# Semaphores for the input loads, and the order of the GpSimd stream's early work

A Trainium2 kernel in raw Bass, reviewed for correctness before it was run.

## The reference

~~~python
import numpy as np
import jax, jax.numpy as jnp
from jax import lax
D_MODEL = 2048
BATCH = 1
SEQ = 256
DEPTH = 1
CHUNK = 64
D_MIX = D_MODEL
D_A = D_MIX // 2
D_B = D_MIX // 4
D_C = D_MIX - D_A - D_B
CONV_A = 3
GMLP_BLOCK = 128
HEADS_B = 4
HEAD_DIM_B = D_B // HEADS_B
CONV_C = 31
D_IN = 3 * D_A + 2 * D_B + 2 * D_C
N_EXPERTS = 32
N_GROUPS = 8
EXPERTS_PER_GROUP = N_EXPERTS // N_GROUPS
TOP_K = 2
D_EXPERT = D_MODEL // 4
MOE_BLOCK = 256
LN_EPS = 1e-5
DEEPNORM_ALPHA = (2 * DEPTH) ** 0.25
DEEPNORM_BETA = (8 * DEPTH) ** -0.25
kernel_name = "hybrid_conv_gmlp_conformer_grouped_moe_deepnorm"
def layer_norm(x, g, b):
    xf = x.astype(jnp.float32)
    mu = jnp.mean(xf, axis=-1, keepdims=True)
    var = jnp.mean(jnp.square(xf - mu), axis=-1, keepdims=True)
    y = (xf - mu) * lax.rsqrt(var + LN_EPS) * g.astype(jnp.float32) + b.astype(jnp.float32)
    return y.astype(x.dtype)
def causal_dwconv(x, w):
    k, c = w.shape
    return lax.conv_general_dilated(
        x, w[:, None, :].astype(x.dtype), window_strides=(1,), padding=[(k - 1, 0)],
        dimension_numbers=("NWC", "WIO", "NWC"), feature_group_count=c)
def spatial_mask(dtype):
    pos = np.arange(GMLP_BLOCK) // CHUNK
    return jnp.asarray(pos[None, :] <= pos[:, None], dtype=dtype)
def hybrid_mixer(x, w_in, conv_a, gate_ws, gate_bs, ln_v_g, ln_v_b,
                 conv_c, conv_c_b, ln_c_g, ln_c_b, w_out):
    bsz, seq, _ = x.shape
    h = jnp.einsum("bsd,de->bse", x, w_in)
    cuts = [int(c) for c in np.cumsum([D_A, D_A, D_A, D_B, D_B, D_C])]
    b_gate, c_gate, xa, u, v, ca, cg = jnp.split(h, cuts, axis=-1)
    y_a = b_gate * causal_dwconv(c_gate * xa, conv_a)
    vn = layer_norm(v, ln_v_g, ln_v_b)
    vb = vn.reshape(bsz, seq // GMLP_BLOCK, GMLP_BLOCK, HEADS_B, HEAD_DIM_B)
    ws = gate_ws * spatial_mask(gate_ws.dtype)[None]
    z = jnp.einsum("hij,bnjhd->bnihd", ws, vb) + gate_bs.T[None, None, :, :, None]
    y_b = u * z.reshape(bsz, seq, D_B)
    glu = ca * jax.nn.sigmoid(cg)
    y_c = causal_dwconv(glu, conv_c) + conv_c_b
    y_c = jax.nn.silu(layer_norm(y_c, ln_c_g, ln_c_b))
    y = jnp.concatenate([y_a, y_b, y_c], axis=-1)
    return jnp.einsum("bse,ed->bsd", y, w_out)
def grouped_moe(x, w_router, b_router, w1, w3, w2):
    bsz, seq, d = x.shape
    xt = x.reshape(-1, d)
    t = xt.shape[0]
    s = jax.nn.sigmoid(jnp.einsum("td,de->te", xt.astype(jnp.float32),
                                  w_router.astype(jnp.float32)))
    sel = (s + b_router.astype(jnp.float32)).reshape(t, N_GROUPS, EXPERTS_PER_GROUP)
    group_score = lax.top_k(sel, TOP_K)[0].sum(-1)
    g_idx = jnp.argmax(group_score, axis=-1)
    cand = jnp.take_along_axis(sel, g_idx[:, None, None], axis=1)[:, 0]
    _, local = lax.top_k(cand, TOP_K)
    e_idx = g_idx[:, None] * EXPERTS_PER_GROUP + local
    s_sel = jnp.take_along_axis(s, e_idx, axis=1)
    gates = s_sel / jnp.sum(s_sel, axis=-1, keepdims=True)
    m = t * TOP_K
    flat_e = e_idx.reshape(m)
    flat_t = jnp.arange(m, dtype=jnp.int32) // TOP_K
    flat_g = gates.reshape(m)
    order = jnp.argsort(flat_e)
    se = flat_e[order]
    counts = jnp.bincount(flat_e, length=N_EXPERTS)
    padded = (counts + MOE_BLOCK - 1) // MOE_BLOCK * MOE_BLOCK
    pend = jnp.cumsum(padded)
    pstart = pend - padded
    start = jnp.cumsum(counts) - counts
    dest = pstart[se] + jnp.arange(m) - start[se]
    n_blocks = -(-m // MOE_BLOCK) + N_EXPERTS
    p = n_blocks * MOE_BLOCK
    slot_t = jnp.full((p,), t, jnp.int32).at[dest].set(flat_t[order])
    slot_g = jnp.zeros((p,), jnp.float32).at[dest].set(flat_g[order])
    blk_e = jnp.minimum(jnp.searchsorted(pend, jnp.arange(n_blocks) * MOE_BLOCK, side="right"),
                        N_EXPERTS - 1)
    x_pad = jnp.concatenate([xt, jnp.zeros((1, d), xt.dtype)], axis=0)
    def expert_block(args):
        tok, e = args
        xb = x_pad[tok]
        hb = jax.nn.silu(xb @ w1[e]) * (xb @ w3[e])
        return hb @ w2[e]
    y_slots = lax.map(expert_block, (slot_t.reshape(n_blocks, MOE_BLOCK), blk_e))
    y_slots = y_slots.reshape(p, d) * slot_g[:, None].astype(y_slots.dtype)
    y = jax.ops.segment_sum(y_slots, slot_t, num_segments=t + 1)[:t]
    return y.reshape(bsz, seq, d)
def setup_inputs(seed: int = 0) -> dict:
    key = jax.random.key(seed)
    ks = jax.random.split(key, 24)
    L, D, E, F = DEPTH, D_MODEL, N_EXPERTS, D_EXPERT
    nrm = lambda k, shape, scale: jax.random.normal(k, shape, jnp.float32) * scale
    return {
        "x": nrm(ks[0], (BATCH, SEQ, D), 1.0),
        "ln_in_g": 1.0 + nrm(ks[1], (D,), 0.02),
        "ln_in_b": nrm(ks[2], (D,), 0.02),
        "w_in": nrm(ks[3], (L, D, D_IN), D ** -0.5),
        "conv_a": nrm(ks[4], (L, CONV_A, D_A), CONV_A ** -0.5),
        "gate_ws": nrm(ks[5], (L, HEADS_B, GMLP_BLOCK, GMLP_BLOCK), GMLP_BLOCK ** -0.5),
        "gate_bs": 1.0 + nrm(ks[6], (L, HEADS_B, GMLP_BLOCK), 0.1),
        "ln_v_g": 1.0 + nrm(ks[7], (L, D_B), 0.02),
        "ln_v_b": nrm(ks[8], (L, D_B), 0.02),
        "conv_c": nrm(ks[9], (L, CONV_C, D_C), CONV_C ** -0.5),
        "conv_c_b": nrm(ks[10], (L, D_C), 0.02),
        "ln_c_g": 1.0 + nrm(ks[11], (L, D_C), 0.02),
        "ln_c_b": nrm(ks[12], (L, D_C), 0.02),
        "w_out": nrm(ks[13], (L, D_MIX, D), DEEPNORM_BETA * D_MIX ** -0.5),
        "ln1_g": 1.0 + nrm(ks[14], (L, D), 0.02),
        "ln1_b": nrm(ks[15], (L, D), 0.02),
        "w_router": nrm(ks[16], (D, E), D ** -0.5),
        "b_router": nrm(ks[17], (E,), 0.01),
        "w1": nrm(ks[18], (L, E, D, F), D ** -0.5),
        "w3": nrm(ks[19], (L, E, D, F), D ** -0.5),
        "w2": nrm(ks[20], (L, E, F, D), DEEPNORM_BETA * F ** -0.5),
        "ln2_g": 1.0 + nrm(ks[21], (L, D), 0.02),
        "ln2_b": nrm(ks[22], (L, D), 0.02),
    }
def reference(x, ln_in_g, ln_in_b, w_in, conv_a, gate_ws, gate_bs, ln_v_g, ln_v_b,
              conv_c, conv_c_b, ln_c_g, ln_c_b, w_out, ln1_g, ln1_b,
              w_router, b_router, w1, w3, w2, ln2_g, ln2_b):
    h = layer_norm(x, ln_in_g, ln_in_b)
    for l in range(DEPTH):
        mix = hybrid_mixer(h, w_in[l], conv_a[l], gate_ws[l], gate_bs[l], ln_v_g[l], ln_v_b[l],
                           conv_c[l], conv_c_b[l], ln_c_g[l], ln_c_b[l], w_out[l])
        h = layer_norm(DEEPNORM_ALPHA * h + mix, ln1_g[l], ln1_b[l])
        ffn = grouped_moe(h, w_router, b_router, w1[l], w3[l], w2[l])
        h = layer_norm(DEEPNORM_ALPHA * h + ffn, ln2_g[l], ln2_b[l])
    return h
_drawn_inputs = setup_inputs
def setup_inputs(seed=0):
    import zlib
    import numpy as np
    out = dict(_drawn_inputs(seed))
    spreads = {}
    factors = {'ln_v_g': 8.0,
     'ln_v_b': 14.447,
     'conv_c_b': 3.38,
     'ln_c_g': 13.762,
     'ln_c_b': 8.0,
     'ln2_g': 7.641,
     'ln2_b': 7.818}
    for name, (base, spread) in spreads.items():
        noise = np.random.default_rng([zlib.crc32(name.encode()), seed]).standard_normal(out[name].shape)
        drawn = base * np.exp(spread * noise) if base else spread * noise
        out[name] = __import__('jax').numpy.asarray(drawn.astype(out[name].dtype))
    for name, factor in factors.items():
        out[name] = (out[name] * factor).astype(out[name].dtype)
    return out
~~~

## The kernel before

This version failed with a semaphore race:

~~~text
SemaphoreRace: DVE (I-7611) waits for semaphore $104 x_loaded0 >= 16, which can be met by SP (I-63) (incremented it to 16) and also by SP (I-64) (incremented it to 32): on hardware the wait may pass after either.
~~~

Parts that the change does not touch are left out, as marked.

~~~python
from contextlib import ExitStack
import concourse.bass as bass
from concourse import mybir
P = 128
F32 = mybir.dt.float32
F32R = mybir.dt.float32r
I32 = mybir.dt.int32
ALU = mybir.AluOpType
ACT = mybir.ActivationFunctionType
AX_X = mybir.AxisListType.X
EPS = 1e-5
ALPHA = 2.0 ** 0.25
FAR = 1e30
def hybrid_layer(nc, x, ln_in_g, ln_in_b, w_in, conv_a, gate_ws, gate_bs, ln_v_g, ln_v_b,
                 conv_c, conv_c_b, ln_c_g, ln_c_b, w_out, ln1_g, ln1_b, w_router, b_router,
                 w1, w3, w2, ln2_g, ln2_b, out):
    _, SEQ, D = x.shape
    TT = SEQ // P
    KT = D // P
    TAPS_A, D_A = conv_a.shape[1:]
    TAPS_C, D_C = conv_c.shape[1:]
    HEADS = gate_ws.shape[1]
    BLK = gate_ws.shape[2]
    D_B = ln_v_g.shape[1]
    E = w_router.shape[1]
    FE = w1.shape[3]
    FT = FE // P
    CW = 512
    CT = CW // P
    NG, GE = 8, 4
    CAP = 64
    BLOCKS = SEQ // CAP
    PAIRS = E // 2
    NC = D // CW
    N_IN = w_in.shape[2] // CW
    N_OUT = NC
    N_MIX = N_IN + N_OUT
    STEP_UNITS = 12
    SLOTS = 8
    TWO = 2
    HALF = KT // 2
    SPLIT_FILLS = 31
    PLACES = SLOTS + 1
    COMBINED = (4, 2)
    HELD = (STEP_UNITS - 2, STEP_UNITS - 1)
    LATE_ROWS = 2
    ROW_A = TAPS_C + 3
    ROWS = ROW_A + 2 * TAPS_A
    PAD_A, PAD_C = TAPS_A - 1, TAPS_C - 1
    assert TT == 2 and BLK == P and D_A == 2 * CW and D_B == D_C == CW and HEADS == CT
    assert TWO * STEP_UNITS % SLOTS == 0 and PAIRS % TWO == 0
    UNIT = 4
    UNITS = KT // UNIT
    U_LEN = UNIT * CW
    UNIT_FLOATS = 2 * U_LEN
    assert UNIT_FLOATS == HALF * CW == TT * D
    N_UNITS = N_MIX * UNITS
    SPLITS = 3
    PRODUCTS = ((0, 0), (0, 1), (1, 0))
    GROUPS = KT // 4
    TURN_BANK = (0, 2, 3, 4, 1, 5, 6, 7)
# ... lines 62 to 66 left out
    N_FIRST = 4
    assert len(in_cols) == N_IN
    with ExitStack() as ctx:
        def sb(name, shape, dt=F32):
            return ctx.enter_context(nc.sbuf_tensor(name, shape, dt))
        def sem(name):
            return ctx.enter_context(nc.semaphore(name))
# ... lines 74 to 78 left out
        slot8 = sb("slot8", [P, UNIT_FLOATS])
        area_a = sb("area_a", [P, TT, D])
        area_b = sb("area_b", [P, TT, D])
        c_at = aligned()
# ... lines 83 to 86 left out
        psum = ctx.enter_context(nc.psum_tensor("psum", [P, 8, CW], F32))
# ... lines 88 to 93 left out
        APART = (c_at - low_at) // (4 * SEQ)
# ... lines 95 to 98 left out
        def raw_unit(u):
            u = u % UNITS
            return ring[:, u // 2, (u % 2) * U_LEN:(u % 2 + 1) * U_LEN].rearrange("p (k c) -> p k c", k=UNIT)
        flat_a = area_a[:].rearrange("p t d -> p (t d)")
        flat_g = area_g[:].rearrange("p t d -> p (t d)")
        def quarter(flat, n):
# ... lines 105 to 125 left out
        gain = sb("gain", [P, 2, KT])
        ident = sb("ident", [P, P])
        ones = sb("ones", [P, P])
        mean_w = sb("mean_w", [P, P])
        before = sb("before", [P, P])
        slot_no = sb("slot_no", [P, 2 * TT, CAP])
        group_key = sb("group_key", [P, TT, NG])
        table_scratch = sb("table_scratch", [P, 2])
        fold = sb("fold", [P, E])
        b_rt = sb("b_rt", [P, E])
        stats = sb("stats", [P, TT, NC, 6])
        mv = sb("mv", [P, TT, 2])
        rstd = sb("rstd", [P, TT, 4])
        v_stats = sb("v_stats", [P, TT, 6])
        c_rstd = sb("c_rstd", [P, 2, SEQ])
        rank = sb("rank", [P, TT, (BLOCKS + 1) * E])
        gate = sb("gate", [P, TT, (BLOCKS + 1) * E])
        one_hot = sb("one_hot", [P, 2, TT, 2 * CAP])
        one_hot_t = sb("one_hot_t", [P, TT, P], F32R)
        slot_gate = sb("slot_gate", [P, 1])
        overflow = sb("overflow", [P, 1], I32)
        flat_d = area_d[:].rearrange("p k s -> p (k s)")
        y_sb = flat_d[:, 0:NC * CW].rearrange("p (b d) -> p b d", b=NC)
        y_high, y_low = (nc.alloc_sbuf_tensor_at(f"y_{name}", [P, 2, CW], F32R, offset=d_at + 4 * 2 * CW * i)
                         for i, name in enumerate(("high", "low")))
        silu_h, hidden, hidden_2, rt_2 = (flat_d[:, n * CW:(n + 1) * CW] for n in (4, 5, 6, 7))
        hidden_t = hidden_2.rearrange("p (f s) -> p f s", f=FT)
        rt = rt_2.rearrange("p (n w) -> p n w", w=TT * E)
        router_w = sb("router_w", [P, 2 * KT * E])
        w_rt, w_scaled = (router_w[:, n * KT * E:(n + 1) * KT * E].rearrange("p (k e) -> p k e", k=KT)
                          for n in range(2))
        w_sums, logit_rows = (one_hot[:, 1, t, 0:2 * E].rearrange("p (r e) -> p r e", r=2) for t in range(2))
        logit_bias = one_hot[:, 0].rearrange("p t s -> p (t s)")[:, 0:TT * E]
        slots = [slot0[:], flat_g, ring[:, SLOTS - 3, :]] + [ring[:, i, :] for i in range(SLOTS - 3)] + [slot8[:]]
        rows_1 = router_w[0:2 * NC, 0:CW]
        logit_part = c_rstd[:, 0, :]
        last_rows_2 = router_w[0:2 * CT, KT * E:KT * E + P]
        last_gain = ln_chan[:].rearrange("p r k -> p (r k)")[:, 0:2 * CT]
        last_n, last_nt = (area_c[:].rearrange("p k s -> p (k s)")[:, i * TT * CW:(i + 1) * TT * CW].rearrange(
            "p (t c) -> p t c", t=TT) for i in range(2))
        LAST_COLS = slice((NC - 1) * CW, NC * CW)
        scaled_row = c_rstd[:].rearrange("p r s -> p (r s)")
        gathered = area_c[:].rearrange("p k s -> p (k s)")[:, 0:KT * P].rearrange("p (k s) -> p k s", k=KT)
        hidden_t_2 = area_c[:].rearrange("p k s -> p (k s)")[:, KT * P:KT * P + CW].rearrange("p (f s) -> p f s", f=FT)
        one_hot_t_2 = nc.alloc_sbuf_tensor_at("one_hot_t_2", [P, TT, P], F32R, offset=c_at + 4 * (KT * P + CW))
        s_brt = sem("router_shift_loaded")
        s_rt, s_g2, s_gain = sem("router_weights_loaded"), sem("ln2_rows_loaded"), sem("gain_loaded")
        s_x = [sem(f"x_loaded{t}") for t in range(TT)]
        s_small, s_ws, s_g, s_vrow, s_out = (
            sem(n) for n in ("rows_loaded", "ws_loaded", "ln_rows_loaded", "v_rows_loaded", "stored"))
        raw_loaded = [sem(f"raw_unit_loaded{i}") for i in range(UNITS)]
        s_ln, ln_turned, ln_chan_ready = sem("ln_rows_loaded_small"), sem("ln_rows_turned"), sem("ln_chan_ready")
        h_cm_ready = [sem(f"h_channel_major_ready{i}") for i in range(2)]
        in_low_pool = sem("in_low_pool_ready")
        loaded = [sem(f"expert_half_loaded{i}") for i in range(PLACES)]
        second_rows = [sem(f"late_second_quarters_loaded{i}") for i in range(3)]
        held_loaded = [sem(f"held_half_loaded{i}") for i in range(2)]
        loaded_again = [sem(f"expert_half_loaded_again{i}") for i in range(SLOTS)]
        s_wide, s_third, s_tail = ([sem(f"last_{name}_columns_loaded{f}") for f in range(FT)]
                                   for name in ("wide", "third", "fourth"))
        high_ready, low_ready = sem("high_ready"), sem("low_ready")
        first_high, first_low = sem("first_unit_high_half"), sem("first_unit_low_half")
        normed_pool = sem("last_input_half_normed")
        in_high, in_low = sem("in_high_ready"), sem("in_low_ready")
        consts = sem("consts_ready")
        units_done = sem("units_done")
        experts_done = sem("expert_units_done")
        drained = [sem(f"psum_drained{i}") for i in range(3)]
        extra_ready, extra_drained = sem("extra_ready"), sem("extra_drained")
        dve_step = sem("dve_step")
        var_ready, root_ready = sem("var_ready"), sem("root_ready")
        scale_ready, normed, stats_done = sem("norm_scale_ready"), sem("normed"), sem("stats_done")
        h0_ready, vn_ready, conv_c_step = sem("h0_ready"), sem("vn_ready"), sem("conv_c_step")
        z_ready, z_used, y_b_done = sem("z_ready"), sem("z_used"), sem("y_b_done")
        c_summed = sem("c_tiles_summed")
        c_mean, c_sq, c_var, c_varused, c_norm, yc_done = (
            sem(n) for n in ("c_mean_ready", "c_squares_ready", "c_var_ready", "c_var_used", "c_normed", "y_c_done"))
        wide_kept = sem("wide_high_part_kept")
        conv_step = sem("conv_a_step")
        x1_ready, rows_scaled = sem("scaled_x1_ready"), sem("ln1_rows_scaled")
        rows_spread, first_sums, s_rows = sem("ln1_rows_spread"), sem("first_tile_sums"), sem("ln1_rows_loaded")
        tile0_done, part_ready, part_kept = sem("first_tile_products_done"), sem("logit_part_ready"), sem("logit_part_kept")
        normed_late = sem("second_half_normed")
        half_summed = sem("first_two_chunks_summed")
        w_sums_ready, rows_summed, rows_kept = sem("w_sums_ready"), sem("rows_summed"), sem("rows_kept")
        r_turned, r_kept, logits_fixed = sem("sums_turned"), sem("sums_kept"), sem("logits_fixed")
        logits_ready, probs_ready, picks_ready, ranks_ready = (
            sem(n) for n in ("logits_ready", "probs_ready", "picks_ready", "ranks_ready"))
        flag_ready = sem("flag_ready")
        onehot_ready = sem("onehot_ready")
        slot_gates_ready, slot_gates_kept = sem("slot_gates_ready"), sem("slot_gates_kept")
        y_high_ready, gates_done = sem("y_high_ready"), sem("token_gates_ready")
        gather_ready, gather_drained = sem("gather_ready"), sem("gather_drained")
        silu_ready, hidden_ready = sem("silu_ready"), sem("hidden_ready")
        s_last_rows, tile0_combined, sums_kept = sem("last_gain_rows_loaded"), sem("last_tile0_combined"), sem("last_sums_kept")
# ... lines 221 to 223 left out
        ht_ready, ht_drained = sem("hidden_t_ready"), sem("hidden_t_drained")
        gt_ready, gt_drained = sem("onehot_t_ready"), sem("onehot_t_drained")
        y_ready, y_drained = sem("y_ready"), sem("y_drained")
        comb_ready, comb_added = sem("combined_ready"), sem("combined_added")
        y_out, first_added = sem("y_out"), sem("last_combined_first_tile_added")
        def slot_of(m):
            assert m not in HELD
            if m >= STEP_UNITS * PAIRS - 2 * SLOTS:
                return slot_of(m - SLOTS)
            return m % PLACES if m < HELD[0] else (m - 2) % PLACES
        LATE = STEP_UNITS * PAIRS - SLOTS - 2
        PRODUCTS_DONE = (STEP_UNITS - 1) * (PAIRS - 2) + 4 * UNITS + FT - 1
        def arrivals(m):
            return 16 * sum(2 if i < SPLIT_FILLS else 1
                            for i in range(m + 1) if i not in HELD and slot_of(i) == slot_of(m))
        SPREAD_BANK = 6
        ln2_slot = slots[slot_of(LATE + 4)]
        ln2_scale, ln2_shift = ln2_slot[:, 0:D], ln2_slot[:, D:2 * D]
        def quarter_of(m, r):
            if m == HELD[1]:
                return flat_a[:, r * D:(r + 1) * D]
            if m == HELD[0]:
                return (flat_d[:, 0:D], area_c[:].rearrange("p k s -> p (k s)")[:, KT * P:KT * P + D])[r]
            return slots[slot_of(m)][:, r * D:(r + 1) * D]
        def chunk_psum(n):
            assert n not in WIDE
            b = 6 if n == 4 else 2 * (n % 3)
            return psum[:, b:b + 2, :]
        WIDE = {3: 0, 5: 0, 6: 4, 7: 0}
        def wide_psum(n):
            banks = psum[:, WIDE[n]:WIDE[n] + CT, :]
            return banks[:, :, 0:SEQ], banks[:, :, SEQ:2 * SEQ]
        def channel_psum(n):
            return chunk_psum(n).rearrange("p b (c s) -> p (b c) s", s=SEQ)
        def spread(row):
            return row.partition_broadcast(P)
        def group_of(g, t):
            half, r = divmod(g, 2)
            rows_of = area_a[:, t, half * D // 2:(half + 1) * D // 2].rearrange("p (s k) -> p k s", s=P)
            return (area_b[:, t, g * CW:(g + 1) * CW].rearrange("p (k s) -> p k s", k=UNIT),
                    rows_of[:, r * UNIT:(r + 1) * UNIT])
        block = ctx.enter_context(nc.Block())
        @block.sync
        def _(sp):
            for t in range(TT):
                for h in range(2):
                    cols = slice(h * D // 2, (h + 1) * D // 2)
                    sp.dma_start(area_a[:, t, cols], x[0, t * P:(t + 1) * P, cols]).then_inc(s_x[t], 16)
            for r, src in enumerate((ln_in_g, ln_in_b)):
                sp.dma_start(ln_rows[r * KT:(r + 1) * KT, :], src.rearrange("(k p) -> k p", p=P)).then_inc(s_ln, 16)
            def half_matrix(j, pair):
                part, i = divmod(j, 2)
                return (w1, w3, w2)[part // 2][0, 2 * pair + i].rearrange("(h p r) d -> h p (r d)", h=2, p=P)[part % 2]
            def load_small():
                sp.dma_start(rows[0:TAPS_C, :], conv_c[0]).then_inc(s_small, 16)
                for r, src in enumerate((conv_c_b, ln_c_g, ln_c_b)):
                    sp.dma_start(rows[TAPS_C + r:TAPS_C + r + 1, :], src).then_inc(s_small, 16)
                for h in range(2):
                    sp.dma_start(rows[ROW_A + h * TAPS_A:ROW_A + (h + 1) * TAPS_A, :],
                                 conv_a[0][:, h * CW:(h + 1) * CW]).then_inc(s_small, 16)
                sp.dma_start(ws_raw[:], gate_ws[0].rearrange("h i j -> i h j")).then_inc(s_ws, 16)
                sp.dma_start(b_rt[:], spread(b_router)).then_inc(s_brt, 16)
                sp.dma_start(w_rt, w_router.rearrange("(k p) e -> p k e", p=P)).then_inc(s_rt, 16)
            def load_norm_rows():
                for r, src in enumerate((ln1_g[0], ln1_b[0])):
                    sp.dma_start(gain[:, r, :].rearrange("p (h k) -> p h k", h=2),
                                 src.rearrange("(h p k) -> p h k", h=2, p=P)).then_inc(s_gain, 16)
                sp.wait_ge(w_sums_ready, 1)
                for r, src in enumerate((ln1_g[0], ln1_b[0])):
                    sp.dma_start(rows_1[r * NC:(r + 1) * NC, :],
                                 src.rearrange("(c w) -> c w", w=CW)).then_inc(s_rows, 16)
            def load_quarter(m, r):
                sp.dma_start(quarter_of(m, r), half_matrix(m % STEP_UNITS, m // STEP_UNITS)[:, r * D:(r + 1) * D]).then_inc(
                    held_loaded[HELD.index(m)] if m in HELD else loaded[slot_of(m)], 16)
            ahead = {UNITS * N_IN + 2 + i: at for i, at in enumerate(((8, 0), (8, 1), (2, 0), (2, 1), (7, 1), (0, 0), (0, 1), (1, 0), (1, 1)))}
            for u in range(N_UNITS):
                n, q = divmod(u, UNITS)
                if n < N_IN:
                    src = w_in[0][:, in_cols[n]:in_cols[n] + CW]
                else:
                    src = w_out[0][:, (n - N_IN) * CW:(n - N_IN + 1) * CW]
                if u >= UNITS:
                    sp.wait_ge(units_done, u - UNITS + 1)
                sp.dma_start(raw_unit(u), src.rearrange("(q k p) c -> q p k c", q=UNITS, p=P)[q]).then_inc(
                    raw_loaded[q], 16)
                if u == UNITS * (N_IN + 2) - 1:
                    load_norm_rows()
                    sp.wait_ge(y_b_done, 1)
                    sp.wait_ge(yc_done, CT)
                    sp.wait_ge(drained[0], 4)
                if u in ahead:
                    load_quarter(*ahead[u])
                if u == UNITS - 1:
                    load_small()
                    sp.dma_start(area_g[:, 0, :], spread(ln_in_g)).then_inc(s_g, 16)
# ... lines 319 to 344 left out
            N_HALVES = PAIRS * STEP_UNITS
# ... lines 346 to 356 left out
            LAST = N_HALVES - 2 * SLOTS
# ... lines 358 to 389 left out
            def load_ln2_rows():
                for r, src in enumerate((ln2_g[0], ln2_b[0])):
                    sp.dma_start(ln2_slot[:, r * D:(r + 1) * D], spread(src)).then_inc(s_g2, 16)
            sp.wait_ge(flag_ready, 1)
            more = sp.value_load(overflow[0:1, 0:1], min_val=0, max_val=1)
            with sp.If(more > 0):
                sp.wait_ge(y_ready, NC * PAIRS)
                with sp.Fori(1, BLOCKS) as b:
                    with sp.Fori(0, PAIRS // TWO) as i2:
                        for n in range(TWO * STEP_UNITS):
                            s, j = divmod(n + STEP_UNITS - SLOTS, STEP_UNITS)
                            unit_used(PAIRS * b + TWO * i2 + (s - 1), j)
                            load_again(n, n % STEP_UNITS, TWO * i2 + n // STEP_UNITS)
                sp.wait_ge(y_ready, NC * PAIRS * BLOCKS)
                load_ln2_rows()
                sp.nop()
            with sp.Else():
                sp.wait_ge(experts_done, PRODUCTS_DONE)
                load_ln2_rows()
                sp.nop()
            for h in range(2):
                for t in range(TT):
                    sp.wait_ge(y_out, TT * h + t + 1)
                    if h == 1:
                        sp.wait_ge(last_out, t + 1)
                    cols = slice(h * D // 2, (h + 1) * D // 2)
                    sp.dma_start(out[0, t * P:(t + 1) * P, cols], area_b[:, t, cols]).then_inc(s_out, 16)
            sp.wait_ge(s_out, 16 * 2 * TT)
        @block.gpsimd
        def _(pool):
            nc.gpsimd.memset(ones[:], 1.0).then_inc(consts, 1)
            nc.gpsimd.memset(mean_w[:], 1.0 / D_C).then_inc(consts, 1)
            pool.wait_ge(consts, 1)
            nc.gpsimd.affine_select(out=ident[:], in_=ones[:], compare_op=ALU.is_equal, fill=0.0, base=0,
                                    pattern=[[-1, P]], channel_multiplier=1).then_inc(consts, 1)
            nc.gpsimd.affine_select(out=before[:], in_=ones[:], compare_op=ALU.is_gt, fill=0.0, base=0,
                                    pattern=[[1, P]], channel_multiplier=-1).then_inc(consts, 1)
            nc.gpsimd.iota(slot_no[:], pattern=[[0, 2 * TT], [1, CAP]], base=1, channel_multiplier=0,
                           allow_small_or_imprecise_dtypes=True).then_inc(consts, 1)
            nc.gpsimd.iota(group_key[:], pattern=[[0, TT], [-1, NG]], base=NG, channel_multiplier=0,
                           allow_small_or_imprecise_dtypes=True).then_inc(consts, 1)
            nc.gpsimd.memset(glu[:, :, 0:PAD_C], 0.0).then_inc(consts, 1)
            nc.gpsimd.memset(gated_x[:, :, 0:PAD_A], 0.0).then_inc(consts, 1)
            pool.wait_ge(consts, 8)
            nc.gpsimd.memset(ws_t[P // 2:P, :, 0:BLK // 2], 0.0).then_inc(consts, 1)
            for t, cols in ((0, slice(D // 2, D)), (1, slice(0, D // 2))):
                pool.wait_ge(scale_ready, t + 1)
                nc.gpsimd.tensor_scalar(area_b[:, t, cols], area_a[:, t, cols], rstd[:, t, 2:3], rstd[:, t, 3:4],
                                        ALU.mult, ALU.add).then_inc(normed_pool, 1)
            def input_low(k):
                pool.wait_ge(in_high, TT * k + 1)
                tiles = slice(4 * k, 4 * k + 4)
                nc.gpsimd.tensor_tensor(in_part[1][:, tiles, 0:P], area_d[:, tiles, 0:P],
                                        in_part[0][:, tiles, 0:P].bitcast(F32), ALU.subtract).then_inc(in_low_pool, 1)
            input_low(0)
            pool.wait_ge(s_rows, 16 * 2)
            nc.gpsimd.tensor_scalar(rows_1, rows_1, ALPHA, None, ALU.mult).then_inc(rows_scaled, 1)
        CONSTS = 9
        @block.tensor
        def _(pe):
            pe.wait_ge(consts, CONSTS)
            def turn_rows(t):
                for g in range(KT // 4):
                    if g % 2 == 0:
                        pe.wait_ge(normed if t == g // 2 else normed_pool, t + 1)
                    for j in range(4):
                        k = 4 * g + j
                        mm = pe.transpose(psum[:, TURN_BANK[GROUPS * t + g], j * P:(j + 1) * P],
                                          area_b[:, t, k * P:(k + 1) * P], ident[:])
                    mm.then_inc(extra_ready, 1)
            pe.wait_ge(s_ln, 16 * 2)
            pe.transpose(psum[:, 7, 0:2 * KT], ln_rows, ident[0:2 * KT, 0:2 * KT]).then_inc(ln_turned, 1)
            def keep_clock(n, bank):
                for _ in range(n):
                    pe.matmul(psum[:, bank, 0:2 * TT * CAP], ones[:], slot_no[:].rearrange("p t s -> p (t s)"),
                              start=True, stop=True)
            keep_clock(1, 4)
            turn_rows(0)
            pe.wait_ge(ln_chan_ready, 1)
            turn_rows(1)
            pe.wait_ge(h_cm_ready[0], 1)
            keep_clock(3, 0)
            def unit(u):
                pe.wait_ge(high_ready, u + 1)
                pe.wait_ge(low_ready, u + 1)
                return w_high[u % SPLITS], w_low[u % UNITS]
            def wide_channels(n, after):
                for q in range(UNITS):
                    high, low = unit(UNITS * n + q)
                    for k in range(UNIT):
                        kk = UNIT * q + k
                        for c in range(CT):
                            chan_cols = slice(c * P, (c + 1) * P)
                            bank = psum[:, WIDE[n] + c, :]
                            pe.matmul(bank.rearrange("p (r s) -> p r s", r=2), high[:, k, chan_cols],
                                      in_both[:, kk:kk + APART + 1:APART, :], start=kk == 0, stop=False,
                                      skip_group_check=True)
                            mm = pe.matmul(bank[:, 0:SEQ], low[:, k, chan_cols], in_part[0][:, kk, :], start=False,
                                           stop=kk == KT - 1, skip_group_check=True)
                    mm.then_inc(units_done, 1)
                    if q in after:
                        after[q]()
            def channels(n, after=()):
# ... lines 493 to 506 left out
                for q in range(UNITS):
# ... lines 508 to 513 left out
                    if n == 0:
                        pe.wait_ge(in_high, TT * (q + 1))
                        pe.wait_ge(in_low_pool, 1)
                        pe.wait_ge(in_low, q + 1)
                    for k in range(UNIT):
# ... lines 519 to 591 left out
            def turn_sums(c):
# ... lines 593 to 598 left out
                for t in range(TT):
# ... lines 600 to 605 left out
                    for j in range(CT):
                        at = c * CW + j * P
                        mm = pe.transpose(psum[:, 6 + t, j * P:(j + 1) * P], area_a[:, t, at:at + P], ident[:])
                    mm.then_inc(r_turned, 1)
            def logits_part(c):
# ... lines 611 to 691 left out
            def combine_apart(it, c):
# ... lines 693 to 697 left out
                if last:
                    for t in range(TT):
                        pe.matmul(psum[:, 2 + t, :], ident[:], area_a[:, t, LAST_COLS], start=True, stop=False)
                pe.wait_ge(y_drained, NC * it + c + 1)
                for t in range(TT):
# ... lines 703 to 879 left out
        def _(act):
# ... lines 881 to 883 left out
            def normalise_half(t):
                act.wait_ge(scale_ready, t + 1)
                cols = slice(t * D // 2, (t + 1) * D // 2)
                act.activation(area_b[:, t, cols], area_a[:, t, cols], ACT.Identity,
                               scale=rstd[:, t, 2:3], bias=rstd[:, t, 3:4]).then_inc(normed, 1)
            def normalise_group(g):
# ... lines 890 to 1097 left out
                    step(it, False)
                    for c in range(NC):
                        keep_y_high(it, c)
                act.nop()
            with act.Else():
                act.nop()
            root(5, slice(0, TT))
            act.wait_ge(scale_ready, TT * 3)
            for t in range(TT):
                act.activation(last_n[:, t, :], psum[:, 2 + t, :], ACT.Identity,
                               scale=rstd[:, t, 2:3], bias=rstd[:, t, 3:4]).then_inc(last_normed, 1)
            for t in range(TT):
                act.wait_ge(last_turned, t + 1)
                for j in range(CT):
                    ins = act.activation(last_nt[:, t, j * P:(j + 1) * P], psum[:, 4 + t, j * P:(j + 1) * P], ACT.Identity,
                                         scale=last_gain[:, j:j + 1], bias=last_gain[:, CT + j:CT + j + 1])
                ins.then_inc(last_scaled, 1)
            for t in range(TT):
                act.wait_ge(last_back, t + 1)
                act.activation(area_b[:, t, LAST_COLS], psum[:, 6 + t, :], ACT.Copy).then_inc(last_out, 1)
        @block.vector
        def _(dve):
            v = nc.vector
            steps = [0]
            def link(ins):
                steps[0] += 1
                ins.then_inc(dve_step, 1)
                dve.wait_ge(dve_step, steps[0])
            def variance(t):
                v.tensor_scalar(rstd[:, t, 0], mv[:, t, 1], EPS, None, ALU.add).then_inc(var_ready, 1)
            def inverse_root(n, t):
                dve.wait_ge(root_ready, n)
                link(v.reciprocal(rstd[:, t, 2], rstd[:, t, 1]))
            def norm_scale(n, one):
                inverse_root(n, one)
                v.scalar_tensor_tensor(out=rstd[:, one, 3], in0=mv[:, one, 0], scalar=-1.0, in1=rstd[:, one, 2],
                                       op0=ALU.mult, op1=ALU.mult).then_inc(scale_ready, one.stop - one.start)
            def scale_shift(t, h):
                dve.wait_ge(s_g, 32)
                cols = slice(h * D // 2, (h + 1) * D // 2)
                dst = area_b[:, t, cols]
                dve.wait_ge(normed if t == h else normed_pool, t + 1)
                link(v.tensor_tensor(dst, dst, area_g[:, 0, cols], ALU.mult))
                v.tensor_tensor(dst, dst, area_g[:, 1, cols], ALU.add).then_inc(h0_ready, 1)
            for t in range(TT):
                for c in range(NC):
                    if c % 2 == 0:
                        dve.wait_ge(s_x[t], 16 * (c // 2 + 1))
                    link(v.bn_stats(stats[:, t, c, :], area_a[:, t, c * CW:(c + 1) * CW]))
                    if t == 1 and c == 0:
                        norm_scale(1, slice(0, 1))
                link(v.bn_aggr(mv[:, t, :], stats[:, t]))
                variance(slice(t, t + 1))
            norm_scale(2, slice(1, 2))
            dve.wait_ge(ln_chan_ready, 1)
            def input_low(q):
                tiles, tokens = slice(4 * q, 4 * q + 4), slice(P if q == 0 else 0, SEQ)
                dve.wait_ge(in_high, TT * (q + 1))
                v.tensor_tensor(in_part[1][:, tiles, tokens], area_d[:, tiles, tokens],
                                in_part[0][:, tiles, tokens].bitcast(F32), ALU.subtract).then_inc(in_low, 1)
            def input_plain(g):
                t, k = divmod(4 * g, KT)
                dve.wait_ge(extra_ready, g + 1)
                for j in range(4):
                    ins = v.tensor_scalar(area_d[:, k + j, t * P:(t + 1) * P],
                                          psum[:, TURN_BANK[g], j * P:(j + 1) * P], ln_chan[:, 0, k + j:k + j + 1],
                                          ln_chan[:, 1, k + j:k + j + 1], ALU.mult, ALU.add)
                ins.then_inc(h_cm_ready[0], 1)
            def low(u):
                dve.wait_ge(high_ready, u + 1)
                v.tensor_tensor(w_low[u % UNITS][:], raw_unit(u), w_high[u % SPLITS][:].bitcast(F32),
                                ALU.subtract).then_inc(low_ready, 1)
            input_plain(0)
            first, rest = slice(0, UNIT // 2), slice(UNIT // 2, UNIT)
            dve.wait_ge(first_high, 1)
            v.tensor_tensor(w_low[0][:, first], raw_unit(0)[:, first], w_high[0][:, first].bitcast(F32),
                            ALU.subtract).then_inc(first_low, 1)
            input_plain(4)
            input_low(0)
            dve.wait_ge(high_ready, 1)
            v.tensor_tensor(w_low[0][:, rest], raw_unit(0)[:, rest], w_high[0][:, rest].bitcast(F32),
                            ALU.subtract).then_inc(low_ready, 1)
            input_plain(1)
            low(1)
            input_low(1)
            input_plain(2)
            low(2)
            input_low(2)
            input_plain(3)
            input_low(3)
            def glu_product():
                dve.wait_ge(drained[0], 1)
                dve.wait_ge(drained[1], 1)
                dve.wait_ge(consts, CONSTS)
                dve.wait_ge(extra_drained, 3)
                dve.wait_ge(h0_ready, 2 * TT)
# ... lines 1194 to 1302 left out
            def residual(n):
                cols = slice((n - N_IN) * CW, (n - N_IN + 1) * CW)
                for t in range(TT):
                    if t == 0:
                        dve.wait_ge(tile0_done, n - N_IN + 1)
                    else:
                        dve.wait_ge(units_done, UNITS * (n + 1))
                    v.scalar_tensor_tensor(out=area_a[:, t, cols], in0=area_b[:, t, cols], scalar=ALPHA,
                                           in1=chunk_psum(n)[:, t, :], op0=ALU.mult, op1=ALU.add).then_inc(
                                               first_sums if t == 0 else drained[n % 3], 1)
                    if t == 0:
                        dve.wait_ge(first_sums, n - N_IN + 1)
                    else:
                        dve.wait_ge(drained[n % 3], n // 3 + 1)
                    link(v.bn_stats(stats[:, t, n - N_IN, :], area_a[:, t, cols]))
                    if n == N_MIX - 1:
                        link(v.bn_aggr(mv[:, t, :], stats[:, t]))
# ... lines 1320 to 1423 left out
            NGT = TT * NG
# ... lines 1425 to 1500 left out
            def keep_combined(c, at):
                dve.wait_ge(comb_ready, c + 1)
                cols = slice(c * CW, (c + 1) * CW)
                v.tensor_scalar(area_a[:, 0, cols], psum[:, at, :], 1.0, None, ALU.mult)
                v.tensor_scalar(area_a[:, 1, cols], psum[:, at + 1, :], 1.0, None, ALU.mult).then_inc(comb_added, 1)
            def add_combined(it, c, at, done=False, fresh=False):
                if fresh:
                    return keep_combined(c, at)
                dve.wait_ge(comb_ready, NC * it + c + 1)
                cols = slice(c * CW, (c + 1) * CW)
                v.tensor_tensor(area_a[:, 0, cols], area_a[:, 0, cols], psum[:, at, :], ALU.add)
                v.tensor_tensor(area_a[:, 1, cols], area_a[:, 1, cols], psum[:, at + 1, :],
                                ALU.add).then_inc(comb_added, 1)
                if done:
                    dve.wait_ge(comb_added, NC * it + c + 1)
                    v.bn_stats(stats[:, 0, c, :], area_a[:, 0, cols])
                    v.bn_stats(stats[:, 1, c, :], area_a[:, 1, cols]).then_inc(stats_done, 1)
            def add_last(c):
                dve.wait_ge(comb_ready, NC * (PAIRS - 1) + c + 1)
                cols = slice(c * CW, (c + 1) * CW)
                for t in range(TT):
                    v.tensor_tensor(area_a[:, t, cols], area_a[:, t, cols], psum[:, 2 * (c % 2) + t, :],
                                    ALU.add).then_inc(comb_added if t == TT - 1 else first_added, 1)
            def last_statistics(c, t):
                cols = slice(c * CW, (c + 1) * CW)
                if t == 0:
                    dve.wait_ge(first_added, c + 1)
                    v.bn_stats(stats[:, 0, c, :], area_a[:, 0, cols])
                else:
                    dve.wait_ge(comb_added, NC * (PAIRS - 1) + c + 1)
                    v.bn_stats(stats[:, 1, c, :], area_a[:, 1, cols]).then_inc(stats_done, 1)
            def last_two_columns():
                last_statistics(1, 0)
# ... lines 1534 to 1549 left out
            def scaled_x1(c):
# ... lines 1551 to 1556 left out
                for t in range(TT):
                    rows_of = area_b[:, t, half * D // 2:(half + 1) * D // 2].rearrange("p (q s) -> p s q", q=2 * UNIT)
                    link(v.tensor_tensor(by_channel(scaled_row), rows_of[:, part * CAP:(part + 1) * CAP],
                                         by_channel(psum[:, SPREAD_BANK, :]), ALU.mult))
                    cols = area_a[:, t, c * CW:(c + 1) * CW]
                    link(v.tensor_tensor(cols, cols, scaled_row, ALU.add))
                    ins = v.tensor_tensor(cols, cols, psum[:, SPREAD_BANK + 1, :], ALU.add)
# ... lines 1564 to 1590 left out
            with dve.If(more > 0):
                last_two_columns()
                for t in range(TT):
                    ins = v.tensor_scalar(area_a[:, t, LAST_COLS], psum[:, 2 + t, :], 1.0, None, ALU.mult)
                ins.then_inc(comb_added, 1)
                dve.wait_ge(gt_ready, PAIRS)
# ... lines 1597 to 1604 left out
                for t in range(TT):
                    ins = v.tensor_scalar(psum[:, 2 + t, :], area_a[:, t, LAST_COLS], 1.0, None, ALU.mult)
                ins.then_inc(sums_kept, 1)
                dve.wait_ge(sums_kept, 1)
# ... lines 1609 to 1614 left out
            for m in range(2 * TT):
                h, t = divmod(m, TT)
                cols = slice(0, D // 2) if h == 0 else slice(D // 2, D - CW)
                link(v.scalar_tensor_tensor(out=area_b[:, t, cols], in0=area_a[:, t, cols], scalar=mv[:, t, 0:1],
                                            in1=ln2_scale[:, cols], op0=ALU.subtract, op1=ALU.mult))
                if m == 0:
# ... lines 1621 to 1624 left out
_INS = ["x", "ln_in_g", "ln_in_b", "w_in", "conv_a", "gate_ws", "gate_bs", "ln_v_g", "ln_v_b", "conv_c",
        "conv_c_b", "ln_c_g", "ln_c_b", "w_out", "ln1_g", "ln1_b", "w_router", "b_router", "w1", "w3", "w2",
        "ln2_g", "ln2_b"]
def kernel(**inputs):
# ... lines 1629 to 1634 left out
    for name in _INS:
        a = _np.ascontiguousarray(inputs[name])
        arrays[f"in_{name}_dram"] = a
        args.append(nc.dram_tensor(f"in_{name}_dram", a.shape, _mybir.dt.from_np(a.dtype), kind="ExternalInput").ap())
    shape = inputs["x"].shape
    args.append(nc.dram_tensor("out_0_dram", shape, _mybir.dt.float32, kind="ExternalOutput").ap())
# ... lines 1641 to 1644 left out
~~~

## The change

The four loads of x (two token tiles, two column halves each) get one semaphore each, so that VectorE can start its statistics on a half as soon as that half has landed and no wait can be met by another half's load. The GpSimd stream also waits for its own preceding instruction before each later step: the two normalised halves, the low part of the first input tiles, and the scaling of the ln1 rows. Arithmetic, layouts and the work of the other engines stay as they were.

~~~diff
--- before.py
+++ after.py
@@ -169,9 +169,9 @@
         hidden_t_2 = area_c[:].rearrange("p k s -> p (k s)")[:, KT * P:KT * P + CW].rearrange("p (f s) -> p f s", f=FT)
         one_hot_t_2 = nc.alloc_sbuf_tensor_at("one_hot_t_2", [P, TT, P], F32R, offset=c_at + 4 * (KT * P + CW))
         s_brt = sem("router_shift_loaded")
         s_rt, s_g2, s_gain = sem("router_weights_loaded"), sem("ln2_rows_loaded"), sem("gain_loaded")
-        s_x = [sem(f"x_loaded{t}") for t in range(TT)]
+        s_x = [[sem(f"x_half_loaded{t}{h}") for h in range(2)] for t in range(TT)]
         s_small, s_ws, s_g, s_vrow, s_out = (
             sem(n) for n in ("rows_loaded", "ws_loaded", "ln_rows_loaded", "v_rows_loaded", "stored"))
         raw_loaded = [sem(f"raw_unit_loaded{i}") for i in range(UNITS)]
         s_ln, ln_turned, ln_chan_ready = sem("ln_rows_loaded_small"), sem("ln_rows_turned"), sem("ln_chan_ready")
@@ -267,9 +267,9 @@
         def _(sp):
             for t in range(TT):
                 for h in range(2):
                     cols = slice(h * D // 2, (h + 1) * D // 2)
-                    sp.dma_start(area_a[:, t, cols], x[0, t * P:(t + 1) * P, cols]).then_inc(s_x[t], 16)
+                    sp.dma_start(area_a[:, t, cols], x[0, t * P:(t + 1) * P, cols]).then_inc(s_x[t][h], 16)
             for r, src in enumerate((ln_in_g, ln_in_b)):
                 sp.dma_start(ln_rows[r * KT:(r + 1) * KT, :], src.rearrange("(k p) -> k p", p=P)).then_inc(s_ln, 16)
             def half_matrix(j, pair):
                 part, i = divmod(j, 2)
@@ -433,16 +433,22 @@
             pool.wait_ge(consts, 8)
             nc.gpsimd.memset(ws_t[P // 2:P, :, 0:BLK // 2], 0.0).then_inc(consts, 1)
             for t, cols in ((0, slice(D // 2, D)), (1, slice(0, D // 2))):
                 pool.wait_ge(scale_ready, t + 1)
+                if t == 0:
+                    pool.wait_ge(consts, 9)
+                else:
+                    pool.wait_ge(normed_pool, 1)
                 nc.gpsimd.tensor_scalar(area_b[:, t, cols], area_a[:, t, cols], rstd[:, t, 2:3], rstd[:, t, 3:4],
                                         ALU.mult, ALU.add).then_inc(normed_pool, 1)
             def input_low(k):
                 pool.wait_ge(in_high, TT * k + 1)
                 tiles = slice(4 * k, 4 * k + 4)
                 nc.gpsimd.tensor_tensor(in_part[1][:, tiles, 0:P], area_d[:, tiles, 0:P],
                                         in_part[0][:, tiles, 0:P].bitcast(F32), ALU.subtract).then_inc(in_low_pool, 1)
+            pool.wait_ge(normed_pool, 2)
             input_low(0)
+            pool.wait_ge(in_low_pool, 1)
             pool.wait_ge(s_rows, 16 * 2)
             nc.gpsimd.tensor_scalar(rows_1, rows_1, ALPHA, None, ALU.mult).then_inc(rows_scaled, 1)
         CONSTS = 9
         @block.tensor
@@ -1141,9 +1147,9 @@
                 v.tensor_tensor(dst, dst, area_g[:, 1, cols], ALU.add).then_inc(h0_ready, 1)
             for t in range(TT):
                 for c in range(NC):
                     if c % 2 == 0:
-                        dve.wait_ge(s_x[t], 16 * (c // 2 + 1))
+                        dve.wait_ge(s_x[t][c // 2], 16)
                     link(v.bn_stats(stats[:, t, c, :], area_a[:, t, c * CW:(c + 1) * CW]))
                     if t == 1 and c == 0:
                         norm_scale(1, slice(0, 1))
                 link(v.bn_aggr(mv[:, t, :], stats[:, t]))
~~~

## The check

The check is the build for the chip, then a run in the instruction-level simulator with its race detector on. The run must end, and the outputs must be finite and agree with the reference within bounds. The ways it can end:

A. it passes
B. a data race: two accesses to the same memory (SBUF, PSUM or DRAM) that nothing orders, a PSUM bank conflict among them
C. a semaphore race: a wait that different increments can meet, or an increment or clear that is not ordered with a wait and can change what the wait sees
D. deadlock or hang: instructions wait on each other for ever, whether the build finds the cycle, the simulator stops, or the run times out
E. NaN or inf turns up in an output or on the way
F. wrong values: finite, but they differ from the reference by more than the check allows
G. a read of memory that was never written or still holds another tile's data, or an access out of bounds
H. the build refuses the kernel: no space, an operand or instruction that the hardware rules do not allow, or a check of the builder such as low-precision accumulation
I. the chip stops the program with an error

## The review, before the run

**x loads.** Each tile formerly had one semaphore for two DMAs, and VectorE waited for 16 and then 32. The Trainium skill's page "DMA: Bandwidth & Descriptors" warns of this: completions from two DMAs in flight can add up to the lower count.

Now `s_x[t][h]` receives exactly one DMA of +16. VectorE waits with `dve.wait_ge(s_x[t][c // 2], 16)`. D = 2048 and CW = 512, so NC = 4. Chunks 0 and 1 lie in columns 0:1024 (h = 0), and chunks 2 and 3 in 1024:2048 (h = 1). The wait is issued at c = 0 and c = 2, so each chunk is covered by the right load. The reported race is closed for both tiles.

**Other readers of x.** ACT's `normalise_half` and the Pool `tensor_scalar` read `area_a` after `scale_ready >= t + 1`. VectorE raises that only after waiting for both halves of the tile. `norm_scale(1, ...)` is issued inside t = 1, c = 0, after tile 0's two waits. No visible line still uses `s_x[t]` as a single semaphore.

**Semaphore space.** The names count to about 141, taking the five `last_*` ones used below the cut. The message puts `x_loaded0`, the fifth created, at $104. The last would then be near $240, so two more fit within 256.

**New Pool waits.**
- `consts` reaches 9: two memsets, two selects, two iotas, two pad memsets and `ws_t`. The new wait for 9 follows the ninth in program order.
- `normed_pool` is raised to 1 and then 2. The waits for 1 and 2 each follow the matching instruction.
- `in_low_pool` is raised once by `input_low(0)`, before its wait.

Every added wait is met by an earlier instruction of the same stream, so none can close a cycle. PE needs `normed_pool >= 1` for `turn_rows(0)`, and this is posted before Pool blocks on `in_high`. `s_rows` was already waited for at the same place.

**Pool order.** `pool.wait_ge(consts, 1)` still follows two memsets that each add 1. The Trainium skill's "GPSIMD Engine Reference" says each core starts an instruction after finishing its share of the one before, and an instruction completes when all eight cores have finished. The `ones` memset therefore completes no later than `mean_w`, and count 1 means `ones`. The same holds for `normed_pool`, which is now explicitly serial as well. A checker that treated Pool completions as unordered would object at `consts >= 1`.

**Other DMA semaphores with several loads.**
- `s_g` (32), `s_rows` (32) and `s_out` (64) are waited for at their full totals in the lines shown.
- `raw_loaded[q]` is refilled only after `units_done >= u - 3`. PE raises that after `high_ready` and `low_ready`, so the earlier wait has already passed.
- `loaded[...]` counts both quarters through `arrivals(m)`. Fill 7 loads quarter 1 early, which is harmless if the consumer waits for the total.
- `s_small`, `s_vrow`, `s_gain`, `s_g2` and the late column semaphores have waits that are not shown.

**PSUM.** The change touches no bank. `keep_clock(3, 0)` rewrites bank 0 only after `h_cm_ready[0] >= 1`, which follows the last read in `input_plain(0)`. The ln transpose in bank 7 is guarded by `ln_chan_ready` before `turn_rows(1)`.

**Data.** `input_low(0)` on Pool reads `area_d` tiles 0–3, written by VectorE, behind a wait on ACT's `in_high` only. It is safe if ACT's unseen code waits for `h_cm_ready[0]` first. `rows_1` overlays `w_rt`, and its load waits for `w_sums_ready`.

**Numerics.** No operand or operation changes, and there is no new uninitialised read.

**Least trust.** The old failure stopped the check on an early instruction, so later parts may not have been judged. The expert weight pipeline and the `drained[...]` counters, which may be raised by more than one engine, are mostly out of view. A second ordering fault there would be the likeliest failure.

Chances: A 0.60, B 0.12, C 0.16, D 0.03, E 0.01, F 0.04, G 0.02, H 0.02, I 0.00.

Forecast: A

## The result

The version passed the check. It also gave the right result on a Trainium2 chip.

## Why

**The input loads.** The earlier version failed because one semaphore took two loads. VectorE's wait for `x_loaded0 >= 16` "can be met by SP (I-63)" and "also by SP (I-64)". After the change each load raises its own semaphore: `.then_inc(s_x[t][h], 16)`.

VectorE waits with `dve.wait_ge(s_x[t][c // 2], 16)`, issued at c = 0 and c = 2. The index is 0 for chunks 0 and 1, which are columns 0:1024, and 1 for chunks 2 and 3, which are columns 1024:2048. These are the two ranges that the loads write. Only one increment can meet each wait.

Two small slips would have broken this (not run). Keeping the old count `16 * (c // 2 + 1)` would ask for 32 at c = 2 from a semaphore that stops at 16, and VectorE would wait for ever. Indexing with `c % 2` would pick semaphore 0 at both waits, so the second half would be read with nothing ordering it after its load.

**Other readers of x.** ACT's `normalise_half` and the two Pool `tensor_scalar` instructions read `area_a` without waiting on the load semaphores. Their order comes through VectorE. It waits for both halves of tile t, runs the linked `bn_stats` and `bn_aggr`, and raises `scale_ready` by one per tile in `norm_scale`. The readers hold on `scale_ready >= t + 1`. Raising `scale_ready` before the c = 2 wait of its tile would have cut this chain.

**The Pool stream.** Each added wait stands after the instruction that meets it:
- the ninth `consts` increment, on the `ws_t` memset, precedes `pool.wait_ge(consts, 9)`;
- the first normalised half precedes `pool.wait_ge(normed_pool, 1)`;
- the second precedes `pool.wait_ge(normed_pool, 2)`;
- `input_low(0)` precedes `pool.wait_ge(in_low_pool, 1)`.

Writing `pool.wait_ge(normed_pool, t + 1)` inside the loop ahead of `tensor_scalar` would have hung (not run). In code order the waiter would stand before the only instruction that can raise that count, on the same stream. PE would then wait in `turn_rows(0)` as well.

The counts fit their readers. Pool normalises columns 1024:2048 of tile 0 first and columns 0:1024 of tile 1 second. `turn_rows` and `scale_shift` ask for `normed_pool >= t + 1` exactly for those halves.

**Shared semaphores that stayed.** `s_ln` still takes several loads, two of them in the lines shown, and so, by its wait for 32, does `s_g`, whose second load is not printed. The wait shown for `s_g` asks for the full 32, so no partial count can release it. `pool.wait_ge(consts, 1)` follows two memsets that each add 1. The pass shows that the check accepts this for two consecutive Pool memsets; it did not accept it for the two consecutive loads issued by SP.

**What is not settled.** No run has only the load semaphores changed. Whether the check needed any of the added Pool waits is therefore unknown. The ordering in the expert pipeline rests on the pass itself, since most of its lines are not printed.

## On a chip

The kernel also gave the right result on a Trainium2 chip, but a right result shows only the completion orders that occurred in that run. The Trainium skill's page "DMA: Bandwidth & Descriptors" says that a DMA's engines finish independently, so two loads on one semaphore can reach 16 before the first has landed; with one semaphore per load, the code rules that out for x on every run.

## The review in hindsight

The forecast was right. The step that decided it was matching each load with its wait: "`s_x[t][h]` receives exactly one DMA of +16", with chunks 0 and 1 under half 0 and chunks 2 and 3 under half 1. The second was that "Every added wait is met by an earlier instruction of the same stream", which ruled out a hang made by the added Pool waits themselves.

The open suspicion about `consts >= 1` was argued from in-order completion and left with a caution about stricter checkers; the pass shows that this check does not object to that wait. The semaphore total of about 141 is an estimate, and the build's acceptance settles the question of space without confirming the number.

One point is missing. The review did not say whether the Pool waits were needed for the repair or only harmless, and the runs cannot tell these apart.

## What to carry to other kernels

When a semaphore counts several DMAs that may be in flight together, a wait below their full total can be met by more than one of them; give each load that is consumed separately its own semaphore, or wait for the total. After such a split, check that the wait's count fell back to one load's increment and that its index picks the load of the columns being read. When waits on a stream's own increments are added, check that each stands after the instruction that raises it.
